# A change to a kernel

A Trainium2 kernel in raw Bass. Each change is traced through the code before it is run; then its result is given, and at the end why.

## The inputs

From the reference program:

~~~python
D_MODEL = 1024
BATCH = 1
SEQ = 512
DEPTH = 1
CHUNK = 64
EPS = 1e-6
NEG_INF = -1e30
SSD_EXPAND = 2
D_SSD = SSD_EXPAND * D_MODEL
SSD_HEAD_DIM = 64
SSD_HEADS = D_SSD // SSD_HEAD_DIM
SSD_GROUPS = 4
SSD_STATE = 128
CONV_K = 4
CONV_DIM = D_SSD + 2 * SSD_GROUPS * SSD_STATE
ATTN_HEAD_DIM = 64
ATTN_HEADS = D_MODEL // ATTN_HEAD_DIM
ATTN_KV_HEADS = 4
ROPE_DIM = ATTN_HEAD_DIM // 4
ROPE_THETA = 500000.0
IDX_HEADS = 8
IDX_DIM = 64
DSA_MAX_TOPK = 256
QBLOCK = 128
IN_SIZES = (D_SSD, CONV_DIM, SSD_HEADS,
            ATTN_HEADS * ATTN_HEAD_DIM, ATTN_KV_HEADS * ATTN_HEAD_DIM, ATTN_KV_HEADS * ATTN_HEAD_DIM,
            IDX_HEADS * IDX_DIM, IDX_DIM, IDX_HEADS,
            D_MODEL, D_MODEL)
IN_DIM = sum(IN_SIZES)
PEER_HEADS = 8
PEER_TOPK = 16
N_KEYS = 128
N_EXPERTS = N_KEYS * N_KEYS
PEER_DKEY = 128
PEER_BLOCK = 128
kernel_name = "hybrid_ssd_dsa_peer_adaln_block"
~~~

The reference program's inputs, by name, type and shape:

~~~text
x: float32 [1, 512, 1024]
c: float32 [1, 1024]
positions: int32 [1, 512]
w_ada: float32 [1, 1024, 6144]
b_ada: float32 [1, 6144]
g_norm1: float32 [1, 1024]
g_norm2: float32 [1, 1024]
w_in: float32 [1, 1024, 9320]
conv_w: float32 [1, 4, 3072]
conv_b: float32 [1, 3072]
dt_bias: float32 [1, 32]
a_log: float32 [1, 32]
d_skip: float32 [1, 32]
g_ssd: float32 [1, 2048]
q_norm_g: float32 [1, 64]
k_norm_g: float32 [1, 64]
w_ssd_br: float32 [1, 2048, 1024]
w_attn_br: float32 [1, 1024, 1024]
w_out: float32 [1, 1024, 1024]
w_peer_q: float32 [1, 1024, 1024]
peer_subkeys: float32 [1, 8, 2, 128, 64]
peer_u: float32 [1, 16384, 1024]
peer_v: float32 [1, 16384, 1024]
~~~

## The kernel

This version passes the check below. Parts that the changes do not touch are left out, as marked.

~~~python
from contextlib import ExitStack
import numpy as np
import concourse.bass as bass
from concourse import mybir
P = 128
T, D = 512, 1024
NT, NK = T // P, D // P
CHUNK = 64
EPS = 1e-6
NEG = -1e30
SSD_H, SSD_P, SSD_G, SSD_N = 32, 64, 4, 128
D_SSD = SSD_H * SSD_P
NY = D_SSD // P
NX = (D_SSD + 2 * SSD_G * SSD_N) // P
CONV_K = 4
AH, KVH, DH = 16, 4, 64
IH = 8
TOPK = 128
ROT = 8
ROPE_THETA = 500000.0
PH, PK, NKEYS = 8, 16, 128
C_Z, C_XBC, C_DT = 0, 2048, 5120
C_Q, C_K, C_QI, C_KI, C_G = 5152, 6176, 6688, 7200, 7272
NSMALL = SSD_H + 64 + IH
CW = 512
GT = 8
NG = NKEYS // GT
TC = 32
NTC = T // TC
TWO_PI = 2 * np.pi
# ... lines 31 to 33 left out
MAGIC = 12582912.0
PI_F = 3.1415925
class Steps:
    def __init__(self, eng, sem):
        self.eng, self.sem, self.n, self.off = eng, sem, 0, 0
    def __call__(self, ins):
        ins.then_inc(self.sem, 1)
        self.n += 1
        return ins
    def wait(self):
        self.eng.wait_ge(self.sem, self.n + self.off)
    def enter(self, i, per):
        self.start, self.per, self.off = self.n, per, i * per
    def leave(self, count):
        assert self.n - self.start == self.per, (self.n - self.start, self.per)
        self.n, self.off = self.start + self.per * count, 0
# ... lines 50 to 56 left out
        self.b1 = self.b0 + blocks
        self.p1 = self.p0 + blocks * (units - 1)
# ... lines 59 to 71 left out
def build(nc, A, stop=99):
    F, R, U32, I32 = mybir.dt.float32, mybir.dt.float32r, mybir.dt.uint32, mybir.dt.int32
    ALU, ACT, AX = mybir.AluOpType, mybir.ActivationFunctionType, mybir.AxisListType
    SMALL, QI, KV, Q, XBC, Z, GATES, BR_S, BR_A, OUT, PQ = sections()
    PU0 = PQ.u1
    BASE = 16512
    KB = 1024
    def at(name, shape, dt, kb):
        return nc.alloc_sbuf_tensor_at(name, shape, dt, offset=BASE + int(kb * KB))
    xT = at("xT", [P, NK, T], F, 0)
    hTh = at("hTh", [P, NK, T], R, 16)
    hTl = at("hTl", [P, NK, T], R, 32)
    raw = at("raw", [P, 4, 1024], F, 48)
    whi = at("whi", [P, 2, 1024], R, 64)
    wlo = at("wlo", [P, 2, 1024], R, 72)
# ... lines 87 to 96 left out
    iota = const("iota", [P, P])
# ... lines 98 to 121 left out
    R0 = 88
# ... lines 123 to 182 left out
    pqT = at("pqT", [P, PH, T], F, R0 + 32)
    skbd = at("skbd", [P, PH, 2, NKEYS], F, R0)
    sc = at("sc", [P, PH, 2, NKEYS], F, R0 + 8)
    cand = at("cand", [P, PH, PK, PK], F, R0 + 16)
    eqa = at("eqa", [P, PH, PK, PK], F, R0 + 24)
    v8 = at("v8", [P, PH, 2, PK], F, R0 + 48)
    i8 = at("i8", [P, PH, 2, PK], U32, R0 + 49)
    if8 = at("if8", [P, PH, 2, PK], F, R0 + 50)
    sv = at("sv", [P, PH, PK], F, R0 + 51)
    ci = at("ci", [P, PH, PK], U32, R0 + 51.5)
    cab = at("cab", [P, 2, PH, PK], U32, R0 + 52)
    cabf = at("cabf", [P, 2, PH, PK], F, R0 + 53)
    sel = at("sel", [P, 3, PH * PK], F, R0 + 54)
    gsm = at("gsm", [P, 2, PH], F, R0 + 55.5)
    selT = at("selT", [P, 3, T], F, R0 + 56)
    oh1 = at("oh1", [P, 8, P], F, R0 + 62)
    oh2 = at("oh2", [P, 8, P], F, R0 + 66)
    gst = at("gst", [P, 2, NKEYS, TC], F, R0 + 76)
    acc = at("acc", [P, NK, T], F, R0)
    ach = at("ach", [P, GT, T], R, R0 + 16)
    acl = at("acl", [P, GT, T], R, R0 + 32)
    gel = at("gel", [P, 2, T], F, R0 + 48)
    gac = at("gac", [P, 2, T], F, R0 + 52)
    gg = at("gg", [P, NTC, GT, TC], F, R0 + 60)
    z_d = nc.dram_tensor("z_scratch", (NT, P, D_SSD), F, kind="Internal").ap()
    g_d = nc.dram_tensor("gates_scratch", (16, P, T), F, kind="Internal").ap()
    acs_d = nc.dram_tensor("acs_scratch", (SSD_H, T), F, kind="Internal").ap()
    w_d = nc.dram_tensor("expert_gates_scratch", (NTC, P, NKEYS * TC), F, kind="Internal").ap()
    ctx = ExitStack()
    with ctx:
        bank = [ctx.enter_context(nc.psum_tensor(f"bank{i}", [P, 512], F)) for i in range(8)]
        def sem(name):
            return ctx.enter_context(nc.semaphore(name))
        raw_full = [sem(f"raw_full{i}") for i in range(4)]
# ... lines 217 to 219 left out
        hi_done, lo_done, unit_used = sem("hi_done"), sem("lo_done"), sem("unit_used")
        acc_done, acc_free = sem("acc_done"), sem("acc_free")
# ... lines 222 to 249 left out
        x1_done, sk_in, sc_done = sem("x1_done"), sem("sk_in"), sem("sc_done")
        sc_full, pk_done, sub_done = sem("sc_full"), sem("pk_done"), sem("sub_done")
        gexp_done, sel_ready, selT_tp = sem("gexp_done"), sem("sel_ready"), sem("selT_tp")
        selT_done, oh_made, w_done = sem("selT_done"), sem("oh_made"), sem("w_done")
        w_evac, up_done, gelu_done = sem("w_evac"), sem("up_done"), sem("gelu_done")
        gated, act_hi, act_ready = sem("gated"), sem("act_hi"), sem("act_ready")
        down_done, added, gg_in = sem("down_done"), sem("added"), sem("gg_in")
        out_made, out_done = sem("out_made"), sem("out_done")
        gate_in = [sem(f"gate_in{k}") for k in range(2)]
        w_out = [sem(f"w_out{k}") for k in range(2)]
        block = ctx.enter_context(nc.Block())
        def last_unit_waits(eng, s, b, j):
            if j == 1:
                if not (isinstance(b, int) and s.b0 + b == 0):
                    eng.wait_ge(acc_done, 4 * s.b0 + b * 4)
            else:
                n = s.p0 + b * (s.units - 1) + max(j - 1, 0)
                if not (isinstance(n, int) and n == 0):
                    eng.wait_ge(unit_used, n)
        def src_n(src):
            return int(np.prod(src.shape[1:]))
        def first_units(sp):
            sp.dma_start(raw[:, 0, 0:2 * NSMALL].rearrange("p (a c) -> p a c", a=2),
                         A["w_small"][0:256, :].rearrange("(a p) c -> p a c", a=2)).then_inc(raw_full[0], 16)
        def expert_free(eng, g, n):
            if n in (0, 1):
                if isinstance(g, int) and g == 0:
                    if n == 0:
                        eng.wait_ge(unit_used, PQ.p1)
                    else:
                        eng.wait_ge(acc_done, 4 * PQ.b1)
                else:
                    eng.wait_ge(down_done, g * GT + (n - 1))
            elif n < GT + 2:
                eng.wait_ge(up_done, g * GT + (n - 1))
            else:
                eng.wait_ge(down_done, g * GT + (n - GT - 1))
        BR_S_free0 = BR_S.b0 - Z.blocks - GATES.blocks
        h_pair = (hTh, hTl)
        def out_t(pe, i):
            pe.wait_ge(o_ready, 2 * i + 2)
            for b in range(2):
                if i:
                    pe.wait_ge(attn_ready, 2 * i)
                for f in range(4):
                    ins = pe.transpose(bank[1 + b][:, f * P:(f + 1) * P], otok[:, (4 * b + f) * P:(4 * b + f + 1) * P], ident[:])
                ins.then_inc(ot_done, 1)
        def picks_t(pe, i):
            pe.wait_ge(sel_ready, i + 1)
            if i:
                pe.wait_ge(selT_done, i)
            for e in range(3):
                ins = pe.transpose(bank[4][:, e * P:(e + 1) * P], sel[:, e], ident[:])
            ins.then_inc(selT_tp, 1)
        @block.sync
        def _(sp):
# ... lines 306 to 325 left out
            def load(src, s, b, j):
                u = s.u0 + j + b * s.units
                if not (isinstance(u, int) and u < 4):
                    sp.wait_ge(lo_done, u - 3)
                sp.dma_start(raw[:, j % 4, 0:src_n(src)]
                             .rearrange("p (a c) -> p a c", a=2), src).then_inc(raw_full[j % 4], 16)
            def unit_src(w, c0, n, j):
                return w[256 * j:256 * j + 256, c0:c0 + n].rearrange("(a p) c -> p a c", a=2)
# ... lines 334 to 353 left out
            with sp.Fori(0, NG) as g:
                for n, src in enumerate((A["U"], A["V"])):
                    for j in range(GT):
                        sp.wait_ge(lo_done, PU0 + 2 * GT * g + GT * n + j - 3)
                        sp.dma_start(raw[:, j % 4, :],
                                     src[bass.ds(g * GT + j, 1)].rearrange("o p n -> p (o n)")).then_inc(raw_full[j % 4], 16)
            for m in range(NK):
                sp.wait_ge(out_made, m + 1)
                sp.dma_start(A["out"][m * P:(m + 1) * P, :], xT[:, m, :]).then_inc(out_done, 16)
            sp.wait_ge(out_done, 16 * NK)
        @block.gpsimd
        def _(pool):
# ... lines 366 to 431 left out
            for half in range(2):
                pool.dma_start(skbd[64 * half:64 * half + 64, :, half, :],
                               skv[64 * half:64 * half + 64]).then_inc(sk_in, 16)
            with pool.Fori(0, NTC // 2) as c:
                for k in range(2):
                    pool.wait_ge(w_evac, 16 * c + 8 * k + 8)
                    pool.dma_start(w_d[bass.ds(c * 2 + k, 1)].rearrange("o p n -> p (o n)"),
                                   gst[:, k].rearrange("p e t -> p (e t)")).then_inc(w_out[k], 16)
            for k in range(2):
                pool.wait_ge(w_out[k], 16 * NTC // 2)
            wv = w_d.rearrange("c p (g n) -> p c g n", n=GT * TC)
            pool.dma_start(gg[:].rearrange("p c e t -> p c (e t)"), wv[:, :, 0, :]).then_inc(gg_in, 16)
            with pool.Fori(1, NG) as g:
                pool.wait_ge(gated, GT * g)
                pool.dma_start(gg[:].rearrange("p c e t -> p c (e t)"),
                               wv[:, :, bass.ds(g, 1), :].rearrange("p c o n -> p c (o n)")).then_inc(gg_in, 16)
            pool.wait_ge(gg_in, 16 * NG)
        @block.scalar
        def _(act):
# ... lines 451 to 665 left out
            for i in range(NT):
                for q in range(4):
                    act.wait_ge(sc_done, 4 * i + q + 1)
                    if i:
                        act.wait_ge(pk_done, i)
                    act.activation(sc[:, 2 * q:2 * q + 2].rearrange("p h a n -> p (h a n)"), bank[q][:],
                                   ACT.Copy).then_inc(sc_full, 1)
                act.wait_ge(sub_done, i + 1)
                act.activation(sv[:], sv[:], ACT.Exp).then_inc(gexp_done, 1)
                act.wait_ge(selT_tp, i + 1)
                act.activation(selT[:, :, i * P:(i + 1) * P],
                               bank[4][:, 0:3 * P].rearrange("p (a t) -> p a t", a=3), ACT.Copy).then_inc(selT_done, 1)
            def gate_evac(c, first):
                for k in range(2):
                    if not first:
                        act.wait_ge(w_out[k], c * 16)
                    for q in range(8):
                        n = 8 * k + q
                        act.wait_ge(w_done, c * 16 + (n + 1))
                        act.activation(gst[:, k, :, 4 * q:4 * q + 4].rearrange("p e t -> p t e"),
                                       bank[5 + n % 2][:].rearrange("p (t e) -> p t e", t=4),
                                       ACT.Copy).then_inc(w_evac, 1)
            gate_evac(0, True)
            with act.Fori(1, NTC // 2) as c:
                gate_evac(c, False)
            def expert_hi(g, n):
                act.wait_ge(raw_full[n % 4], 16 * (PU0 // 4 + n // 4 + 1) + g * 64)
                expert_free(act, g, n)
                act.activation(whi[:, n % 2], raw[:, n % 4], ACT.Copy).then_inc(hi_done, 1)
            def group(g, is_last):
                for n in range(2 * GT):
                    if n < 2 * GT - 1:
                        expert_hi(g, n + 1)
                    elif not is_last:
                        expert_hi(g + 1, 0)
                    if n < GT:
                        act.wait_ge(up_done, g * GT + (n + 1))
                        gd = g * GT + (n - 1)
                        if not (isinstance(gd, int) and gd <= 0):
                            act.wait_ge(gated, gd)
                        act.activation(gel[:, n % 2], bank[n % 2][:], ACT.Gelu).then_inc(gelu_done, 1)
                        act.wait_ge(gated, g * GT + (n + 1))
                        if not (isinstance(g, int) and g == 0):
                            act.wait_ge(down_done, g * GT)
                        act.activation(ach[:, n], gac[:, n % 2], ACT.Copy).then_inc(act_hi, 1)
            group(0, False)
            with act.Fori(1, NG - 1) as g:
                group(g, False)
            group(NG - 1, True)
        @block.vector
        def _(dve):
            step = Steps(dve, dve_step)
            def do(ins):
                step(ins)
                step.wait()
            def lo(s, b, j):
                dve.wait_ge(hi_done, s.u0 + j + 1 + b * s.units)
                n = 2 * NSMALL if s is SMALL else 1024
                dve.tensor_tensor(wlo[:, j % 2, 0:n], raw[:, j % 4, 0:n], whi[:, j % 2, 0:n].bitcast(F),
                                  ALU.subtract).then_inc(lo_done, 1)
# ... lines 726 to 962 left out
            def bc(x, n=SSD_P):
                return x.unsqueeze(2).to_broadcast([P, x.shape[1], n])
# ... lines 965 to 1090 left out
            dve.wait_ge(hi_done, PU0 + 1)
            dve.tensor_tensor(wlo[:, 0], raw[:, 0], whi[:, 0].bitcast(F), ALU.subtract).then_inc(lo_done, 1)
            for i in range(NT):
                dve.wait_ge(sc_full, 4 * i + 4)
                for h in range(PH):
                    for e in range(2):
                        row = sc[:, h, e]
# ... lines 1098 to 1104 left out
                dve.sem_inc(pk_done, 1)
# ... lines 1106 to 1139 left out
                dve.tensor_tensor(sel[:, 2].rearrange("p (h k) -> p h k", k=PK), sv[:],
                                  gsm[:, 1].unsqueeze(2).to_broadcast([P, PH, PK]), ALU.mult).then_inc(sel_ready, 1)
                dve.wait_ge(sel_ready, i + 1)
            dve.wait_ge(selT_done, NT)
            def onehots(c, first):
                sT = selT[:].rearrange("p a t -> p (a t)")
                for n in range(2 * TC):
                    r = n % 8
                    if n % 4 == 0 and not (first and n < 8):
                        dve.wait_ge(w_done, c * 16 + (n // 4 - 1))
                    t = c * 64 + n
                    step(dve.tensor_scalar(oh1[:, r], iota[:], sT[:, bass.ds(t, 1)],
                                           sT[:, bass.ds(t + 2 * T, 1)], ALU.is_equal, ALU.mult))
                    ins = dve.tensor_scalar(oh2[:, r], iota[:], sT[:, bass.ds(t + T, 1)], None, ALU.is_equal)
                    if n % 4 == 3:
                        ins.then_inc(oh_made, 1)
                    else:
                        step(ins)
# ... lines 1158 to 1160 left out
            step.n += (NTC // 2 - 2) * (2 * TC + 3 * TC // 2)
            do(dve.memset(acc[:], 0.0))
            def expert_lo(g, n):
                dve.wait_ge(hi_done, PU0 + n + 1 + g * (2 * GT))
                dve.tensor_tensor(wlo[:, n % 2], raw[:, n % 4], whi[:, n % 2].bitcast(F), ALU.subtract).then_inc(lo_done, 1)
            def group(g, is_last):
                for n in range(2 * GT):
                    if n < 2 * GT - 1:
                        expert_lo(g, n + 1)
                    elif not is_last:
                        expert_lo(g + 1, 0)
                    if n < GT:
                        if n == 0:
                            dve.wait_ge(gg_in, 16 + g * 16)
                        dve.wait_ge(gelu_done, g * GT + (n + 1))
                        if not (isinstance(g, int) and g == 0 and n < 2):
                            dve.wait_ge(act_ready, g * GT + (n - 1))
                        dve.tensor_tensor(gac[:, n % 2].rearrange("p (c t) -> p c t", t=TC),
                                          gel[:, n % 2].rearrange("p (c t) -> p c t", t=TC),
                                          gg[:, :, n, :], ALU.mult).then_inc(gated, 1)
                        dve.wait_ge(act_hi, g * GT + (n + 1))
                        dve.tensor_tensor(acl[:, n], gac[:, n % 2], ach[:, n].bitcast(F), ALU.subtract).then_inc(act_ready, 1)
                    else:
                        m = n - GT
                        dve.wait_ge(down_done, g * GT + (m + 1))
                        if not (isinstance(g, int) and g == 0):
                            dve.wait_ge(added, g * GT + (m - GT + 1))
                        dve.tensor_tensor(acc[:, m], acc[:, m], bank[2 + m % 2][:], ALU.add).then_inc(added, 1)
            group(0, False)
            with dve.Fori(1, NG - 1) as g:
                group(g, False)
            group(NG - 1, True)
            for m in range(NK):
                dve.wait_ge(added, GT * (NG - 1) + m + 1)
                dve.scalar_tensor_tensor(xT[:, m], acc[:, m], mod[:, 40 + m:41 + m], xT[:, m], ALU.mult,
                                         ALU.add).then_inc(out_made, 1)
        @block.tensor
        def _(pe):
# ... lines 1199 to 1401 left out
            pe.wait_ge(sk_in, 32)
            pe.wait_ge(acc_free, 4 * (PQ.b1 - 8))
            for i in range(NT):
                for q in range(4):
                    if i:
                        pe.wait_ge(sc_full, 4 * (i - 1) + q + 1)
                    for h in range(2):
                        hh = 2 * q + h
                        ins = pe.matmul(bank[q][:, 256 * h:256 * h + 256], pqT[:, hh, i * P:(i + 1) * P],
                                        skbd[:, hh].rearrange("p a n -> p (a n)"), start=True, stop=True)
                    ins.then_inc(sc_done, 1)
                if i:
                    picks_t(pe, i - 1)
            picks_t(pe, NT - 1)
            def gate_tiles(c, first):
                for n in range(16):
                    pe.wait_ge(oh_made, c * 16 + (n + 1))
                    if not (first and n < 2):
                        pe.wait_ge(w_evac, c * 16 + (n - 1))
                    for q in range(4):
                        r = (4 * n + q) % 8
                        ins = pe.matmul(bank[5 + n % 2][:, q * P:(q + 1) * P], oh2[:, r], oh1[:, r], start=True, stop=True)
                    ins.then_inc(w_done, 1)
            gate_tiles(0, True)
            with pe.Fori(1, NTC // 2) as c:
                gate_tiles(c, False)
            def group(g, first):
                for n in range(2 * GT):
                    pe.wait_ge(lo_done, PU0 + n + 1 + g * (2 * GT))
                    up = n < GT
                    o = bank[n % 2] if up else bank[2 + n % 2]
                    if up and not (first and n < 2):
                        pe.wait_ge(gelu_done, g * GT + (n - 1))
                    if not up and not (first and n < GT + 2):
                        pe.wait_ge(added, g * GT + (n - GT - 1))
                    for k in range(NK):
                        if n == GT:
                            pe.wait_ge(act_ready, g * GT + (k + 1))
                        wh, wl = whi[:, n % 2, k * P:(k + 1) * P], wlo[:, n % 2, k * P:(k + 1) * P]
                        xh, xl = (hTh[:, k], hTl[:, k]) if up else (ach[:, k], acl[:, k])
                        for q, (x, y) in enumerate(((wh, xh), (wh, xl), (wl, xh))):
                            ins = pe.matmul(o[:], x, y, start=(k == 0 and q == 0), stop=(k == NK - 1 and q == 2))
                    ins.then_inc(up_done if up else down_done, 1)
            group(0, True)
            with pe.Fori(1, NG) as g:
                group(g, False)
IN_NAMES = ("xT", "cT", "pos", "w_ada", "b_ada", "g1", "g2", "w_in", "w_small", "conv_w", "conv_b", "dt_bias",
# ... lines 1449 to 1467 left out
def kernel(**inputs):
# ... lines 1469 to 1472 left out
    aps = {n: nc.dram_tensor(n, arrays[n].shape, mybir.dt.from_np(arrays[n].dtype), kind="ExternalInput").ap()
           for n in IN_NAMES}
    aps["out"] = nc.dram_tensor("out", (D, T), mybir.dt.float32, kind="ExternalOutput").ap()
# ... lines 1476 to 1479 left out
~~~

## The check

Each version is built for the chip and then run in the instruction-level simulator with its race detector on. The run must end, and the outputs must be finite and agree with the reference within bounds. A version can fail by a data race, a semaphore race, a deadlock, NaN or inf, wrong values, a read of memory that it has not written, or a refusal by the build. The simulator fills memory that was never written with NaN and refuses most reads of bytes that still belong to an earlier tile.

## Change 1, to the kernel above

~~~diff
--- before.py
+++ after.py
@@ -27,6 +27,12 @@
 NG = NKEYS // GT
 TC = 32
 NTC = T // TC
+NUP = NKEYS
+ROUTE = 16
+GATE0 = NT * ROUTE
+GATE1 = GATE0 + 4
+TAIL0 = GATE1 + T // 16
+TAIL1 = TAIL0 + 16
 TWO_PI = 2 * np.pi
 C1 = 6.28125
 C2 = float(np.float32(int((TWO_PI - C1) * 2 ** 21) / 2 ** 21))
@@ -181,32 +187,34 @@
     hf2 = at("hf2", [P, NK, T], F, R0 + 16)
     rms2 = at("rms2", [P, 2, T], F, R0 + 64)
     pqT = at("pqT", [P, PH, T], F, R0 + 32)
-    skbd = at("skbd", [P, PH, 2, NKEYS], F, R0)
-    sc = at("sc", [P, PH, 2, NKEYS], F, R0 + 8)
-    cand = at("cand", [P, PH, PK, PK], F, R0 + 16)
-    eqa = at("eqa", [P, PH, PK, PK], F, R0 + 24)
-    v8 = at("v8", [P, PH, 2, PK], F, R0 + 48)
-    i8 = at("i8", [P, PH, 2, PK], U32, R0 + 49)
-    if8 = at("if8", [P, PH, 2, PK], F, R0 + 50)
-    sv = at("sv", [P, PH, PK], F, R0 + 51)
-    ci = at("ci", [P, PH, PK], U32, R0 + 51.5)
-    cab = at("cab", [P, 2, PH, PK], U32, R0 + 52)
-    cabf = at("cabf", [P, 2, PH, PK], F, R0 + 53)
-    sel = at("sel", [P, 3, PH * PK], F, R0 + 54)
-    gsm = at("gsm", [P, 2, PH], F, R0 + 55.5)
-    selT = at("selT", [P, 3, T], F, R0 + 56)
-    oh1 = at("oh1", [P, 8, P], F, R0 + 62)
-    oh2 = at("oh2", [P, 8, P], F, R0 + 66)
-    gst = at("gst", [P, 2, NKEYS, TC], F, R0 + 76)
+    sc = at("sc", [P, NT, PH, 2, NKEYS], F, R0)
+    skbd = at("skbd", [P, PH, 2, NKEYS], F, R0 + 48)
+    cand = at("cand", [P, PH, PK, PK], F, R0 + 56)
+    eqa = at("eqa", [P, PH, PK, PK], F, R0 + 64)
+    v8 = at("v8", [P, PH, 2, PK], F, R0 + 72)
+    i8 = at("i8", [P, PH, 2, PK], U32, R0 + 73)
+    if8 = at("if8", [P, PH, 2, PK], F, R0 + 74)
+    sv = at("sv", [P, PH, PK], F, R0 + 75)
+    ci = at("ci", [P, PH, PK], U32, R0 + 75.5)
+    cab = at("cab", [P, 2, PH, PK], U32, R0 + 76)
+    cabf = at("cabf", [P, 2, PH, PK], F, R0 + 77)
+    sel = at("sel", [P, 3, PH * PK], F, R0 + 78)
+    gsm = at("gsm", [P, 2, PH], F, R0 + 79.5)
+    oh1 = at("oh1", [P, 8, 2, P], R, R0 + 80)
+    oh2 = at("oh2", [P, 8, P], R, R0 + 88)
+    selT = at("selT", [P, 3, T], F, R0 + 92)
+    ghl = at("ghl", [P, 2, T], R, R0 + 98)
+    gst = at("gst", [P, 2, NKEYS, TC], F, R0 + 32)
     acc = at("acc", [P, NK, T], F, R0)
-    ach = at("ach", [P, GT, T], R, R0 + 16)
-    acl = at("acl", [P, GT, T], R, R0 + 32)
-    gel = at("gel", [P, 2, T], F, R0 + 48)
-    gac = at("gac", [P, 2, T], F, R0 + 52)
-    gg = at("gg", [P, NTC, GT, TC], F, R0 + 60)
+    ach = at("ach", [P, 2, GT, T], R, R0 + 16)
+    acl = at("acl", [P, 2, GT, T], R, R0 + 48)
+    ain = at("ain", [P, GT, T], F, R0 + 80)
+    gg = at("gg", [P, NTC, GT, TC], F, R0 + 96)
+    gel = at("gel", [P, 2, T], F, R0 + 112)
     z_d = nc.dram_tensor("z_scratch", (NT, P, D_SSD), F, kind="Internal").ap()
     g_d = nc.dram_tensor("gates_scratch", (16, P, T), F, kind="Internal").ap()
     acs_d = nc.dram_tensor("acs_scratch", (SSD_H, T), F, kind="Internal").ap()
+    a_d = nc.dram_tensor("activations_scratch", (NUP, P, T), F, kind="Internal").ap()
     w_d = nc.dram_tensor("expert_gates_scratch", (NTC, P, NKEYS * TC), F, kind="Internal").ap()
     ctx = ExitStack()
     with ctx:
@@ -248,15 +256,18 @@
         a_split_hi, a_split, gate_used = sem("a_split_hi"), sem("a_split"), sem("gate_used")
         mg_done, m_hi, m_split = sem("mg_done"), sem("m_hi"), sem("m_split")
         x1_done, sk_in, sc_done = sem("x1_done"), sem("sk_in"), sem("sc_done")
-        sc_full, pk_done, sub_done = sem("sc_full"), sem("pk_done"), sem("sub_done")
+        sc_full, sub_done = sem("sc_full"), sem("sub_done")
         gexp_done, sel_ready, selT_tp = sem("gexp_done"), sem("sel_ready"), sem("selT_tp")
         selT_done, oh_made, w_done = sem("selT_done"), sem("oh_made"), sem("w_done")
         w_evac, up_done, gelu_done = sem("w_evac"), sem("up_done"), sem("gelu_done")
         gated, act_hi, act_ready = sem("gated"), sem("act_hi"), sem("act_ready")
         down_done, added, gg_in = sem("down_done"), sem("added"), sem("gg_in")
+        up_split = sem("up_split")
+        ain_in, ghl_hi = sem("ain_in"), sem("ghl_hi")
         out_made, out_done = sem("out_made"), sem("out_done")
         gate_in = [sem(f"gate_in{k}") for k in range(2)]
         w_out = [sem(f"w_out{k}") for k in range(2)]
+        spilled = [sem(f"spilled{k}") for k in range(2)]
         block = ctx.enter_context(nc.Block())
         def last_unit_waits(eng, s, b, j):
             if j == 1:
@@ -271,19 +282,23 @@
         def first_units(sp):
             sp.dma_start(raw[:, 0, 0:2 * NSMALL].rearrange("p (a c) -> p a c", a=2),
                          A["w_small"][0:256, :].rearrange("(a p) c -> p a c", a=2)).then_inc(raw_full[0], 16)
-        def expert_free(eng, g, n):
-            if n in (0, 1):
-                if isinstance(g, int) and g == 0:
-                    if n == 0:
-                        eng.wait_ge(unit_used, PQ.p1)
-                    else:
-                        eng.wait_ge(acc_done, 4 * PQ.b1)
+        def expert_free(eng, n, r=0):
+            if isinstance(r, int) and n + r < 2:
+                if n + r == 0:
+                    eng.wait_ge(unit_used, PQ.p1)
                 else:
-                    eng.wait_ge(down_done, g * GT + (n - 1))
-            elif n < GT + 2:
-                eng.wait_ge(up_done, g * GT + (n - 1))
+                    eng.wait_ge(acc_done, 4 * PQ.b1)
             else:
-                eng.wait_ge(down_done, g * GT + (n - GT - 1))
+                eng.wait_ge(up_done, r + (n - 1))
+        def down_free(eng, n, r=0):
+            if isinstance(r, int) and n + r < 2:
+                eng.wait_ge(up_done, NUP - 1 + n + r)
+            else:
+                eng.wait_ge(down_done, r + (n - 1))
+        def picks_evac(i):
+            nc.scalar.wait_ge(selT_tp, i + 1)
+            nc.scalar.activation(selT[:, :, i * P:(i + 1) * P],
+                                 bank[4][:, 0:3 * P].rearrange("p (a t) -> p a t", a=3), ACT.Copy).then_inc(selT_done, 1)
         BR_S_free0 = BR_S.b0 - Z.blocks - GATES.blocks
         h_pair = (hTh, hTl)
         def out_t(pe, i):
@@ -351,12 +366,16 @@
                         load(cols[j][:, :, bass.ds(b, 1), :].rearrange("p a o c -> p a (o c)"), s, b, j)
             if stop <= 4:
                 return
-            with sp.Fori(0, NG) as g:
-                for n, src in enumerate((A["U"], A["V"])):
-                    for j in range(GT):
-                        sp.wait_ge(lo_done, PU0 + 2 * GT * g + GT * n + j - 3)
-                        sp.dma_start(raw[:, j % 4, :],
-                                     src[bass.ds(g * GT + j, 1)].rearrange("o p n -> p (o n)")).then_inc(raw_full[j % 4], 16)
+            for src, split, n0, last, n1 in ((A["U"], up_split, 0, lo_done, PU0), (A["V"], lo_done, PU0, up_split, NUP)):
+                four = src.rearrange("(c j) p n -> j c p n", j=4)
+                for j in range(4):
+                    sp.wait_ge(last, n1 + j - 3)
+                    sp.dma_start(raw[:, j, :], four[j][0]).then_inc(raw_full[j], 16)
+                with sp.Fori(1, NUP // 4) as c:
+                    for j in range(4):
+                        sp.wait_ge(split, c * 4 + (n0 + j - 3))
+                        sp.dma_start(raw[:, j, :], four[j][bass.ds(c, 1)].rearrange("o p n -> p (o n)")
+                                     ).then_inc(raw_full[j], 16)
             for m in range(NK):
                 sp.wait_ge(out_made, m + 1)
                 sp.dma_start(A["out"][m * P:(m + 1) * P, :], xT[:, m, :]).then_inc(out_done, 16)
@@ -432,20 +451,33 @@
             for half in range(2):
                 pool.dma_start(skbd[64 * half:64 * half + 64, :, half, :],
                                skv[64 * half:64 * half + 64]).then_inc(sk_in, 16)
-            with pool.Fori(0, NTC // 2) as c:
-                for k in range(2):
-                    pool.wait_ge(w_evac, 16 * c + 8 * k + 8)
-                    pool.dma_start(w_d[bass.ds(c * 2 + k, 1)].rearrange("o p n -> p (o n)"),
-                                   gst[:, k].rearrange("p e t -> p (e t)")).then_inc(w_out[k], 16)
+            pool.wait_ge(sk_in, 32)
+            def up_lo(n, r=0):
+                pool.wait_ge(hi_done, r + (PU0 + n + 1))
+                pool.tensor_tensor(wlo[:, n % 2], raw[:, n % 4], whi[:, n % 2].bitcast(F), ALU.subtract).then_inc(up_split, 1)
+            wv = w_d.rearrange("c p (g n) -> p c g n", n=GT * TC)
+            av = a_d.rearrange("(g e) p t -> g p e t", e=GT)
+            def load_group(g):
+                pool.dma_start(ain[:], av[bass.ds(g, 1)].rearrange("o p e t -> p (o e) t")).then_inc(ain_in, 16)
+                pool.dma_start(gg[:].rearrange("p c e t -> p c (e t)"),
+                               wv[:, :, bass.ds(g, 1), :].rearrange("p c o n -> p c (o n)")).then_inc(gg_in, 16)
+            with pool.Fori(0, TAIL0 + 8, 4) as r:
+                for j in range(4):
+                    up_lo(j, r)
             for k in range(2):
                 pool.wait_ge(w_out[k], 16 * NTC // 2)
-            wv = w_d.rearrange("c p (g n) -> p c g n", n=GT * TC)
-            pool.dma_start(gg[:].rearrange("p c e t -> p c (e t)"), wv[:, :, 0, :]).then_inc(gg_in, 16)
+                pool.wait_ge(spilled[k], 16 * GT // 2)
+            load_group(0)
+            with pool.Fori(TAIL0 + 8, NUP, 4) as r:
+                for j in range(4):
+                    up_lo(j, r)
+            for k in range(2):
+                pool.wait_ge(spilled[k], 16 * NUP // 2)
             with pool.Fori(1, NG) as g:
-                pool.wait_ge(gated, GT * g)
-                pool.dma_start(gg[:].rearrange("p c e t -> p c (e t)"),
-                               wv[:, :, bass.ds(g, 1), :].rearrange("p c o n -> p c (o n)")).then_inc(gg_in, 16)
+                pool.wait_ge(act_ready, g * GT)
+                load_group(g)
             pool.wait_ge(gg_in, 16 * NG)
+            pool.wait_ge(ain_in, 16 * NG)
         @block.scalar
         def _(act):
             step = Steps(act, act_step)
@@ -663,55 +695,96 @@
                     act.activation(pqT[:, 4 * b + t], bank[t][:], ACT.Copy).then_inc(acc_free, 1)
             if stop <= 4:
                 return
+            for n in range(4 * NT):
+                act.wait_ge(sc_done, n + 1)
+                act.activation(sc[:, n // 4, 2 * (n % 4):2 * (n % 4) + 2].rearrange("p h a n -> p (h a n)"),
+                               bank[2 + n % 2][:], ACT.Copy).then_inc(sc_full, 1)
+            av = a_d.rearrange("(c j) p t -> j c p t", j=4)
+            def up_hi(n, r=0):
+                act.wait_ge(raw_full[n % 4], 16 * (PU0 // 4 + n // 4 + 1) + r * 4)
+                expert_free(act, n, r)
+                act.activation(whi[:, n % 2], raw[:, n % 4], ACT.Copy).then_inc(hi_done, 1)
+            def down_hi(n, r=0):
+                act.wait_ge(raw_full[n % 4], 16 * ((PU0 + NUP) // 4 + n // 4 + 1) + r * 4)
+                down_free(act, n, r)
+                act.activation(whi[:, n % 2], raw[:, n % 4], ACT.Copy).then_inc(hi_done, 1)
+            def up_unit(n, c=0, is_last=False, first=False):
+                r = c * 4
+                if is_last:
+                    down_hi(0)
+                else:
+                    up_hi(n + 1, r)
+                act.wait_ge(up_done, r + (n + 1))
+                if not first:
+                    act.wait_ge(spilled[n % 2], 16 * (n // 2) + r * 8)
+                act.activation(gel[:, n % 2], bank[n % 2][:], ACT.Gelu).then_inc(gelu_done, 1)
+                act.wait_ge(gelu_done, r + (n + 1))
+                act.dma_start(av[n % 4][bass.ds(c + n // 4, 1)].rearrange("o p t -> p (o t)"), gel[:, n % 2]).then_inc(spilled[n % 2], 16)
+            def act_part(g, t, par):
+                act.wait_ge(gated, g * GT + (t + 1))
+                act.activation(ach[:, par, t], ain[:, t], ACT.Copy).then_inc(act_hi, 1)
             for i in range(NT):
-                for q in range(4):
-                    act.wait_ge(sc_done, 4 * i + q + 1)
-                    if i:
-                        act.wait_ge(pk_done, i)
-                    act.activation(sc[:, 2 * q:2 * q + 2].rearrange("p h a n -> p (h a n)"), bank[q][:],
-                                   ACT.Copy).then_inc(sc_full, 1)
+                if i == 0:
+                    for n in range(4):
+                        up_unit(n, first=n < 2)
+                with act.Fori(ROUTE // 4 * i + (1 if i == 0 else 0), ROUTE // 4 * (i + 1)) as c:
+                    for n in range(4):
+                        up_unit(n, c)
                 act.wait_ge(sub_done, i + 1)
                 act.activation(sv[:], sv[:], ACT.Exp).then_inc(gexp_done, 1)
-                act.wait_ge(selT_tp, i + 1)
-                act.activation(selT[:, :, i * P:(i + 1) * P],
-                               bank[4][:, 0:3 * P].rearrange("p (a t) -> p a t", a=3), ACT.Copy).then_inc(selT_done, 1)
-            def gate_evac(c, first):
-                for k in range(2):
-                    if not first:
-                        act.wait_ge(w_out[k], c * 16)
-                    for q in range(8):
-                        n = 8 * k + q
-                        act.wait_ge(w_done, c * 16 + (n + 1))
-                        act.activation(gst[:, k, :, 4 * q:4 * q + 4].rearrange("p e t -> p t e"),
-                                       bank[5 + n % 2][:].rearrange("p (t e) -> p t e", t=4),
-                                       ACT.Copy).then_inc(w_evac, 1)
-            gate_evac(0, True)
-            with act.Fori(1, NTC // 2) as c:
-                gate_evac(c, False)
-            def expert_hi(g, n):
-                act.wait_ge(raw_full[n % 4], 16 * (PU0 // 4 + n // 4 + 1) + g * 64)
-                expert_free(act, g, n)
-                act.activation(whi[:, n % 2], raw[:, n % 4], ACT.Copy).then_inc(hi_done, 1)
-            def group(g, is_last):
-                for n in range(2 * GT):
-                    if n < 2 * GT - 1:
-                        expert_hi(g, n + 1)
-                    elif not is_last:
-                        expert_hi(g + 1, 0)
-                    if n < GT:
-                        act.wait_ge(up_done, g * GT + (n + 1))
-                        gd = g * GT + (n - 1)
-                        if not (isinstance(gd, int) and gd <= 0):
-                            act.wait_ge(gated, gd)
-                        act.activation(gel[:, n % 2], bank[n % 2][:], ACT.Gelu).then_inc(gelu_done, 1)
-                        act.wait_ge(gated, g * GT + (n + 1))
-                        if not (isinstance(g, int) and g == 0):
+                if i:
+                    picks_evac(i - 1)
+            for n in range(4):
+                up_unit(GATE0 + n)
+            picks_evac(NT - 1)
+            act.activation(ghl[:, 0], selT[:, 2], ACT.Copy).then_inc(ghl_hi, 1)
+            def gate_evac(c, n, first):
+                k = n // 2
+                if n % 2 == 0 and not first:
+                    act.wait_ge(w_out[k], c * 16)
+                for q in range(4):
+                    act.wait_ge(w_done, c * 16 + (4 * n + q + 1))
+                    c0 = 16 * (n % 2) + 4 * q
+                    act.activation(gst[:, k, :, c0:c0 + 4].rearrange("p e t -> p t e"),
+                                   bank[5 + q % 2][:].rearrange("p (t e) -> p t e", t=4), ACT.Copy).then_inc(w_evac, 1)
+                if n % 2 == 1:
+                    act.wait_ge(w_evac, c * 16 + (4 * n + 4))
+                    act.dma_start(wpair[bass.ds(c, 1), k].rearrange("o p n -> p (o n)"),
+                                  gst[:, k].rearrange("p e t -> p (e t)")).then_inc(w_out[k], 16)
+            wpair = w_d.rearrange("(c k) p n -> c k p n", k=2)
+            for n in range(4):
+                up_unit(GATE1 + n)
+                gate_evac(0, n, True)
+            with act.Fori(1, (TAIL0 - GATE1) // 4) as c:
+                for n in range(4):
+                    up_unit(n, c + GATE1 // 4)
+                    gate_evac(c, n, False)
+            with act.Fori(TAIL0 // 4, TAIL1 // 4) as c:
+                for n in range(4):
+                    up_unit(n, c)
+            for t in range(GT):
+                act_part(0, t, 0)
+            with act.Fori(TAIL1 // 4, NUP // 4 - 1) as c:
+                for n in range(4):
+                    up_unit(n, c)
+            for n in range(4):
+                up_unit(NUP - 4 + n, 0, is_last=n == 3)
+            def down_group(g, par, first, is_last):
+                for m in range(GT):
+                    if not (is_last and m == GT - 1):
+                        down_hi(par * GT + m + 1, (g - par) * GT)
+                    if m >= 4 and not is_last:
+                        if m == 4 and not first:
                             act.wait_ge(down_done, g * GT)
-                        act.activation(ach[:, n], gac[:, n % 2], ACT.Copy).then_inc(act_hi, 1)
-            group(0, False)
-            with act.Fori(1, NG - 1) as g:
-                group(g, False)
-            group(NG - 1, True)
+                        for t in (2 * (m - 4), 2 * (m - 4) + 1):
+                            act_part(g + 1, t, 1 - par)
+            down_group(0, 0, True, False)
+            down_group(1, 1, False, False)
+            with act.Fori(2, NG - 2, 2) as g:
+                down_group(g, 0, False, False)
+                down_group(g + 1, 1, False, False)
+            down_group(NG - 2, 0, False, False)
+            down_group(NG - 1, 1, False, True)
         @block.vector
         def _(dve):
             step = Steps(dve, dve_step)
@@ -1088,13 +1161,11 @@
                     lo(PQ, 1, 0)
             if stop <= 4:
                 return
-            dve.wait_ge(hi_done, PU0 + 1)
-            dve.tensor_tensor(wlo[:, 0], raw[:, 0], whi[:, 0].bitcast(F), ALU.subtract).then_inc(lo_done, 1)
             for i in range(NT):
                 dve.wait_ge(sc_full, 4 * i + 4)
                 for h in range(PH):
                     for e in range(2):
-                        row = sc[:, h, e]
+                        row = sc[:, i, h, e]
                         do(dve.max(v8[:, h, e, 0:8], row))
                         step(dve.max_index(i8[:, h, e, 0:8], v8[:, h, e, 0:8], row))
                         step.wait()
@@ -1102,7 +1173,6 @@
                         do(dve.max(v8[:, h, e, 8:16], row))
                         step(dve.max_index(i8[:, h, e, 8:16], v8[:, h, e, 8:16], row))
                 step.wait()
-                dve.sem_inc(pk_done, 1)
                 step(dve.tensor_copy(if8[:], i8[:]))
                 for h in range(PH):
                     step(dve.tensor_tensor(cand[:, h], v8[:, h, 0].unsqueeze(2).to_broadcast([P, PK, PK]),
@@ -1140,17 +1210,20 @@
                 dve.tensor_tensor(sel[:, 2].rearrange("p (h k) -> p h k", k=PK), sv[:],
                                   gsm[:, 1].unsqueeze(2).to_broadcast([P, PH, PK]), ALU.mult).then_inc(sel_ready, 1)
                 dve.wait_ge(sel_ready, i + 1)
-            dve.wait_ge(selT_done, NT)
+            dve.wait_ge(ghl_hi, 1)
+            do(dve.tensor_tensor(ghl[:, 1], selT[:, 2], ghl[:, 0].bitcast(F), ALU.subtract))
             def onehots(c, first):
                 sT = selT[:].rearrange("p a t -> p (a t)")
+                gT = ghl[:].rearrange("p a t -> p (a t)").bitcast(F)
                 for n in range(2 * TC):
-                    r = n % 8
+                    q = n % 8
                     if n % 4 == 0 and not (first and n < 8):
                         dve.wait_ge(w_done, c * 16 + (n // 4 - 1))
                     t = c * 64 + n
-                    step(dve.tensor_scalar(oh1[:, r], iota[:], sT[:, bass.ds(t, 1)],
-                                           sT[:, bass.ds(t + 2 * T, 1)], ALU.is_equal, ALU.mult))
-                    ins = dve.tensor_scalar(oh2[:, r], iota[:], sT[:, bass.ds(t + T, 1)], None, ALU.is_equal)
+                    for e in range(2):
+                        step(dve.tensor_scalar(oh1[:, q, e], iota[:], sT[:, bass.ds(t, 1)],
+                                               gT[:, bass.ds(t + e * T, 1)], ALU.is_equal, ALU.mult))
+                    ins = dve.tensor_scalar(oh2[:, q], iota[:], sT[:, bass.ds(t + T, 1)], None, ALU.is_equal)
                     if n % 4 == 3:
                         ins.then_inc(oh_made, 1)
                     else:
@@ -1158,38 +1231,48 @@
             onehots(0, True)
             with dve.Fori(1, NTC // 2) as c:
                 onehots(c, False)
-            step.n += (NTC // 2 - 2) * (2 * TC + 3 * TC // 2)
+            step.n += (NTC // 2 - 2) * (2 * 2 * TC + 3 * TC // 2)
+            dve.wait_ge(w_done, T // 4)
             do(dve.memset(acc[:], 0.0))
-            def expert_lo(g, n):
-                dve.wait_ge(hi_done, PU0 + n + 1 + g * (2 * GT))
+            def gate_tiles(g, ts, par):
+                for t in ts:
+                    dve.tensor_tensor(ain[:, t].rearrange("p (c t) -> p c t", t=TC),
+                                      ain[:, t].rearrange("p (c t) -> p c t", t=TC), gg[:, :, t, :],
+                                      ALU.mult).then_inc(gated, 1)
+                for t in ts:
+                    dve.wait_ge(act_hi, g * GT + (t + 1))
+                    dve.tensor_tensor(acl[:, par, t], ain[:, t], ach[:, par, t].bitcast(F), ALU.subtract).then_inc(act_ready, 1)
+            for t in range(0, GT, 2):
+                if t == 0:
+                    dve.wait_ge(ain_in, 16)
+                    dve.wait_ge(gg_in, 16)
+                gate_tiles(0, (t, t + 1), 0)
+            def down_lo(n, r=0):
+                dve.wait_ge(hi_done, r + (PU0 + NUP + n + 1))
                 dve.tensor_tensor(wlo[:, n % 2], raw[:, n % 4], whi[:, n % 2].bitcast(F), ALU.subtract).then_inc(lo_done, 1)
-            def group(g, is_last):
-                for n in range(2 * GT):
-                    if n < 2 * GT - 1:
-                        expert_lo(g, n + 1)
-                    elif not is_last:
-                        expert_lo(g + 1, 0)
-                    if n < GT:
-                        if n == 0:
-                            dve.wait_ge(gg_in, 16 + g * 16)
-                        dve.wait_ge(gelu_done, g * GT + (n + 1))
-                        if not (isinstance(g, int) and g == 0 and n < 2):
-                            dve.wait_ge(act_ready, g * GT + (n - 1))
-                        dve.tensor_tensor(gac[:, n % 2].rearrange("p (c t) -> p c t", t=TC),
-                                          gel[:, n % 2].rearrange("p (c t) -> p c t", t=TC),
-                                          gg[:, :, n, :], ALU.mult).then_inc(gated, 1)
-                        dve.wait_ge(act_hi, g * GT + (n + 1))
-                        dve.tensor_tensor(acl[:, n], gac[:, n % 2], ach[:, n].bitcast(F), ALU.subtract).then_inc(act_ready, 1)
-                    else:
-                        m = n - GT
-                        dve.wait_ge(down_done, g * GT + (m + 1))
-                        if not (isinstance(g, int) and g == 0):
-                            dve.wait_ge(added, g * GT + (m - GT + 1))
-                        dve.tensor_tensor(acc[:, m], acc[:, m], bank[2 + m % 2][:], ALU.add).then_inc(added, 1)
-            group(0, False)
-            with dve.Fori(1, NG - 1) as g:
-                group(g, False)
-            group(NG - 1, True)
+            def down_group(g, par, first, is_last):
+                for m in range(GT):
+                    if not (is_last and m == GT - 1):
+                        down_lo(par * GT + m + 1, (g - par) * GT)
+                    if m >= 4 and not is_last:
+                        if m == 4:
+                            dve.wait_ge(ain_in, 16 * (2) + g * 16)
+                            dve.wait_ge(gg_in, 16 * (2) + g * 16)
+                            if not first:
+                                dve.wait_ge(down_done, g * GT)
+                        gate_tiles(g + 1, (2 * (m - 4), 2 * (m - 4) + 1), 1 - par)
+                    dve.wait_ge(down_done, g * GT + (m + 1))
+                    if not first:
+                        dve.wait_ge(added, g * GT + (m - GT + 1))
+                    dve.tensor_tensor(acc[:, m], acc[:, m], bank[2 + m % 2][:], ALU.add).then_inc(added, 1)
+            down_lo(0)
+            down_group(0, 0, True, False)
+            down_group(1, 1, False, False)
+            with dve.Fori(2, NG - 2, 2) as g:
+                down_group(g, 0, False, False)
+                down_group(g + 1, 1, False, False)
+            down_group(NG - 2, 0, False, False)
+            down_group(NG - 1, 1, False, True)
             for m in range(NK):
                 dve.wait_ge(added, GT * (NG - 1) + m + 1)
                 dve.scalar_tensor_tensor(xT[:, m], acc[:, m], mod[:, 40 + m:41 + m], xT[:, m], ALU.mult,
@@ -1401,50 +1484,76 @@
                 return
             pe.wait_ge(sk_in, 32)
             pe.wait_ge(acc_free, 4 * (PQ.b1 - 8))
+            for n in range(4 * NT):
+                i = n // 4
+                if n >= 2:
+                    pe.wait_ge(sc_full, n - 1)
+                for h in range(2):
+                    hh = 2 * (n % 4) + h
+                    ins = pe.matmul(bank[2 + n % 2][:, 256 * h:256 * h + 256], pqT[:, hh, i * P:(i + 1) * P],
+                                    skbd[:, hh].rearrange("p a n -> p (a n)"), start=True, stop=True)
+                ins.then_inc(sc_done, 1)
+            def three_pass(o, slot, xh, xl, wait=None):
+                for k in range(NK):
+                    if wait:
+                        wait(k)
+                    wh, wl = whi[:, slot, k * P:(k + 1) * P], wlo[:, slot, k * P:(k + 1) * P]
+                    for q, (x, y) in enumerate(((wh, xh(k)), (wh, xl(k)), (wl, xh(k)))):
+                        ins = pe.matmul(o[:], x, y, start=(k == 0 and q == 0), stop=(k == NK - 1 and q == 2))
+                return ins
+            def up_unit(n, r=0, first=False):
+                pe.wait_ge(up_split, r + (n + 1))
+                if not first:
+                    pe.wait_ge(gelu_done, r + (n - 1))
+                three_pass(bank[n % 2], n % 2, lambda k: hTh[:, k], lambda k: hTl[:, k]).then_inc(up_done, 1)
+            def gate_banks(c, n, first):
+                for q in range(4):
+                    pe.wait_ge(oh_made, c * 16 + (4 * n + q + 1))
+                    if not (first and n == 0 and q < 2):
+                        pe.wait_ge(w_evac, c * 16 + (4 * n + q - 1))
+                    for k in range(4):
+                        s = (4 * q + k) % 8
+                        for e in range(2):
+                            ins = pe.matmul(bank[5 + q % 2][:, k * P:(k + 1) * P], oh2[:, s], oh1[:, s, e],
+                                            start=(e == 0), stop=(e == 1))
+                    ins.then_inc(w_done, 1)
             for i in range(NT):
-                for q in range(4):
-                    if i:
-                        pe.wait_ge(sc_full, 4 * (i - 1) + q + 1)
-                    for h in range(2):
-                        hh = 2 * q + h
-                        ins = pe.matmul(bank[q][:, 256 * h:256 * h + 256], pqT[:, hh, i * P:(i + 1) * P],
-                                        skbd[:, hh].rearrange("p a n -> p (a n)"), start=True, stop=True)
-                    ins.then_inc(sc_done, 1)
+                if i == 0:
+                    for n in range(4):
+                        up_unit(n, first=n < 2)
+                with pe.Fori(ROUTE * i + (4 if i == 0 else 0), ROUTE * (i + 1), 4) as r:
+                    for n in range(4):
+                        up_unit(n, r)
                 if i:
                     picks_t(pe, i - 1)
+            for n in range(4):
+                up_unit(GATE0 + n)
             picks_t(pe, NT - 1)
-            def gate_tiles(c, first):
-                for n in range(16):
-                    pe.wait_ge(oh_made, c * 16 + (n + 1))
-                    if not (first and n < 2):
-                        pe.wait_ge(w_evac, c * 16 + (n - 1))
-                    for q in range(4):
-                        r = (4 * n + q) % 8
-                        ins = pe.matmul(bank[5 + n % 2][:, q * P:(q + 1) * P], oh2[:, r], oh1[:, r], start=True, stop=True)
-                    ins.then_inc(w_done, 1)
-            gate_tiles(0, True)
-            with pe.Fori(1, NTC // 2) as c:
-                gate_tiles(c, False)
-            def group(g, first):
-                for n in range(2 * GT):
-                    pe.wait_ge(lo_done, PU0 + n + 1 + g * (2 * GT))
-                    up = n < GT
-                    o = bank[n % 2] if up else bank[2 + n % 2]
-                    if up and not (first and n < 2):
-                        pe.wait_ge(gelu_done, g * GT + (n - 1))
-                    if not up and not (first and n < GT + 2):
-                        pe.wait_ge(added, g * GT + (n - GT - 1))
-                    for k in range(NK):
-                        if n == GT:
-                            pe.wait_ge(act_ready, g * GT + (k + 1))
-                        wh, wl = whi[:, n % 2, k * P:(k + 1) * P], wlo[:, n % 2, k * P:(k + 1) * P]
-                        xh, xl = (hTh[:, k], hTl[:, k]) if up else (ach[:, k], acl[:, k])
-                        for q, (x, y) in enumerate(((wh, xh), (wh, xl), (wl, xh))):
-                            ins = pe.matmul(o[:], x, y, start=(k == 0 and q == 0), stop=(k == NK - 1 and q == 2))
-                    ins.then_inc(up_done if up else down_done, 1)
-            group(0, True)
-            with pe.Fori(1, NG) as g:
-                group(g, False)
+            for n in range(4):
+                up_unit(GATE1 + n)
+                gate_banks(0, n, True)
+            with pe.Fori(1, (TAIL0 - GATE1) // 4) as c:
+                for n in range(4):
+                    up_unit(n, c * 4 + GATE1)
+                    gate_banks(c, n, False)
+            with pe.Fori(TAIL0, NUP, 4) as r:
+                for n in range(4):
+                    up_unit(n, r)
+            def down_group(g, par, first):
+                for m in range(GT):
+                    pe.wait_ge(lo_done, g * GT + (PU0 + m + 1))
+                    if first and m < 2:
+                        pe.wait_ge(sc_full, 4 * NT)
+                    else:
+                        pe.wait_ge(added, g * GT + (m - 1))
+                    three_pass(bank[2 + m % 2], m % 2, lambda k: ach[:, par, k], lambda k: acl[:, par, k],
+                               (lambda k: pe.wait_ge(act_ready, g * GT + (k + 1))) if m == 0 else None
+                               ).then_inc(down_done, 1)
+            down_group(0, 0, True)
+            down_group(1, 1, False)
+            with pe.Fori(2, NG, 2) as g:
+                down_group(g, 0, False)
+                down_group(g + 1, 1, False)
 IN_NAMES = ("xT", "cT", "pos", "w_ada", "b_ada", "g1", "g2", "w_in", "w_small", "conv_w", "conv_b", "dt_bias",
             "a_log", "d_skip", "g_ssd", "q_g", "k_g", "w_ssd_br", "w_attn_br", "w_out", "w_peer_q", "subkeys", "U", "V")
 def lay_out(inp):
~~~

### Trace

1. The diff, hunk by hunk.
 - Constants: NUP=128, ROUTE=16, GATE0=64, GATE1=68, TAIL0=100, TAIL1=116.
 - SBUF map from R0: `sc` 0-32, `skbd` 48-56, `cand`/`eqa` 56-72, small arrays 72-79.5, `oh1` 80-88, `oh2` 88-92, `selT` 92-98, `ghl` 98-102, `gst` 32-64. Later tenants: `acc` 0-16, `ach` 16-48, `acl` 48-80, `ain` 80-96, `gg` 96-112, `gel` 112-116. New DRAM `a_d`.
 - Semaphores: `pk_done` goes; `up_split`, `ain_in`, `ghl_hi`, `spilled[2]` arrive.
 - Helpers: `expert_free` changes, `down_free` and `picks_evac` are new.
 - sync: all U units first, then all V units.
 - gpsimd: subtracts for U units (`up_lo`), `load_group` of `ain` and `gg`.
 - scalar: score copies into `sc`, up units with spills, routing, `ghl`, gate evacuation and its DMA, down groups.
 - vector: `pk_done` and the `selT_done` wait go; `ghl[:, 1]`, two `oh1` one-hots per token, `gate_tiles`, `down_lo`.
 - tensor: scores in banks 2/3, up units in 0/1, picks in 4, gates in 5/6, down in 2/3.

2. Space. The highest end among the changed tensors is 16512 + (88+116)*1024 = 225408 bytes, 3968 bytes below 229376. `gel` is 2*512*4 = 4 KiB, so it ends at R0+116 as counted. It fits.

3. Raw slots. U, first four: `sp.wait_ge(last, n1 + j - 3)` gives lo_done PU0-3..PU0, the previous user of slot j. Middle trip c=10, j=2: up_split >= 39 means unit 38, the previous user of slot 2, is split. V starts at up_split >= 125..128. V at c=31, j=3: lo_done >= PU0+124, that is down unit 123, the previous user of slot 3. Thresholds in `up_hi` (16*(PU0//4+n//4+1)+4r) and `down_hi` match 16 per slot use.

4. Who makes `whi` for unit 0? `up_unit(0)` issues `up_hi(1)`. Unit 0 was also absent from the old printed expert code, so it lies in the left-out lines. If a left-out line calls `expert_free(act, 0, 0)`, both signatures take the same branch. No change is visible there.

5. wlo/whi slots. `up_hi(n)` waits up_done >= n-1, so unit n-2 on that slot is finished; `up_lo` runs after that hi_done. Down units 0 and 1 wait up_done 127 and 128; unit 5 waits down_done 4. These are the preceding users of the slots. The subtract is SBUF to SBUF on GpSimd, which may touch SBUF.

6. Unit counts on scalar: 0..3, then c=1..3, then 4i..4i+3 up to 63; 64..67; 68..71; c=1..7 at 72..99; 100..115; 116..123; 124..127. Tensor runs the same ranges with the same interleaving. Pool trips are 27 and 5, 128 units in all. The unit before the pool stop is 107, which scalar reaches without `load_group(0)`; the scalar part that needs `ain` follows unit 115. No cycle there.

7. Spills. Unit U waits spilled[U%2] >= 16*(U//2): unit 2 waits 16, unit 70 waits 560. Only one DMA per semaphore is in flight, so 16 counts are not mixed. `act.wait_ge(gelu_done, r + (n + 1))` precedes the DMA that reads `gel`. Pool waits 64 on both before `load_group(0)` (units 0..7) and 1024 before later groups.

8. `load_group(0)` overwrites `oh1`, `oh2`, `selT`, `ghl`. Pool waits w_out[k] >= 128, which follows all w_evac, hence all w_done and oh_made. All readers of those bytes have finished. Later groups wait act_ready g*8, after both reads of `ain` and the multiply that reads `gg`.

9. `gst` over `pqT`, `skbd`, `cand`: written after w_done, which follows the score matmuls and the vector routing through oh_made. `acl` and `ach` over `gst`: written after gated, through ain_in, through the pool's w_out waits. `skbd` at its new place meets tenants in left-out lines; not judged.

10. Gates. `oh1` and `oh2` are float32r, written by vector. Each k block opens with `start=(e == 0)` and closes at e=1 before the next block. The Trainium skill says `first_mm` clears bits and not data, so finished columns survive. Step bookkeeping: 128 + 48 per trip equals 2*2*TC + 3*TC//2 = 176.

11. Down groups. Group 0, m=4: vector waits ain_in 32, which needs act_ready 8 and all spills; available. Group 1, m=4 refills parity 0 after down_done 8. PE unit g=1, m=0 waits added 7, unit 6 on bank 2. Last: act_part stops through `is_last`, 128 units end with n=16 omitted. Counts close.

12. Routing on scalar: exp(i) now precedes `picks_evac(i-1)`. Does vector wait selT_done or selT_tp before sub_done? That lies in left-out lines 1106 to 1139, so a cycle cannot be shown; with selT_tp PE's `picks_t(i-1)` depends only on earlier units and sel_ready.

13. The new `ghl` read. The scalar lines in order are `picks_evac(NT - 1)`, which issues `nc.scalar.activation(selT[:, :, i * P:(i + 1) * P], ...).then_inc(selT_done, 1)` for columns 384..511, and then `act.activation(ghl[:, 0], selT[:, 2], ACT.Copy).then_inc(ghl_hi, 1)`. Does anything hold the second until the first has written? Quarters 0..2: PE's `picks_t(i)` waits selT_done i, and scalar waits selT_tp i+1, so quarters 0, 1, 2 are ordered by selT_tp 4. The last quarter is signalled by selT_done 4. Scalar waits selT_done nowhere in the printed code, and no other wait stands between the two instructions.

14. Is issue order on ScalarE enough? The Trainium skill's Vector page reports stale reads between consecutive instructions on one engine with no semaphore, a ScalarE accumulator result used as the next instruction's scale among them, and that a same-engine read-after-write is treated as needing one. Strict FIFO is the queue's order, not visibility of the write. The kernel's own style agrees: vector uses `do`, waits sel_ready after its own `sel` write, and waits `added` on its own `acc`. The 128 columns `selT[:, 2, 384:512]` are therefore read unordered.

15. Consequence elsewhere: vector's `dve.wait_ge(selT_done, NT)` is also removed, and `ghl_hi` is the only signal issued after the last quarter's write that it sees before it reads `selT[:, 2]` and goes on to read `selT` in `onehots`. The last quarter's write is ordered with those reads only if the scalar copy itself was ordered after it, which step 13 denies. Same root.

16. Weighing. The unwaited scalar read of the last quarter of `selT` exists on every schedule and comes before the gates are built. The other candidate, a cycle through an unseen selT wait, rests on lines not printed. The forecast is that the race detector reports a read of `selT` unordered with its write.

Verdict before the run: it fails with a data race (chance of passing: 16 in 100).

### Result

The version failed with a data race.

~~~text
RaceCondition: Single-core race (core 0)
READ(selT_159) without proper synchronization with prior op WRITE(selT_159) which is Activation instruction #742, but this READ is only synchronized with Activation instructions through #740.
Prior Instruction I-2594 : ACT Activation wait:S[selT_tp]>=4 out=[dt.float32@selT_159_set+384:[[1536, 128], [512, 3], [1, 128]]] in=[dt.float32@bank4_set:[[512, 128], [1, 384]], 0, 1, 0] func=ActivationFunctionType.Copy  update:S[selT_done]++1
Current Instruction I-2595 : ACT Activation out=[dt.float32r@ghl_160_set:[[1024, 128], [1, 512]]] in=[dt.float32@selT_159_set+1024:[[1536, 128], [1, 512]], 0, 1, 0] func=ActivationFunctionType.Copy  update:S[ghl_hi]++1
~~~

## Trying a fix

Step 13 found this fault. I-2594 is picks_evac(NT - 1), signalling selT_done; I-2595 is the ghl[:, 0] copy, with no wait. Columns 384..511 of selT[:, 2] are the unordered overlap. ScalarE must wait for selT_done to reach 4.

~~~diff
--- before.py
+++ after.py
@@ -738,4 +738,5 @@
                 up_unit(GATE0 + n)
             picks_evac(NT - 1)
+            act.wait_ge(selT_done, NT)
             act.activation(ghl[:, 0], selT[:, 2], ACT.Copy).then_inc(ghl_hi, 1)
             def gate_evac(c, n, first):
~~~

The four picks_evac calls raise selT_done to exactly NT = 4, all before the new wait, so it adds no cycle. ghl_hi then also carries the order of the selT writes to VectorE, whose own selT_done wait was removed. The run stopped at this copy, so the gate, spill and down phases are untested; a second fault in their overlaid memory or counts is the main risk. Chance of passing: 77 in 100.

The patched version passed the check.

The run confirms that one wait suffices in the simulator; the patched version was not run on a chip. It cures the fault and keeps the whole change, giving up only a start of the `ghl` copy before the last `selT` write ends. No other printed place needs mending. The forecast calls the "spill" phase untested, but scalar issues the spills of units 0 to 67 before this copy.

## Why change 1 failed

The deciding rule, that program order on one engine does not order a write with a later read, comes from the message and from the Trainium skill's Vector page. Before the change, scalar never read `selT`; vector did, behind `dve.wait_ge(selT_done, NT)`. What a chip would return here was not run. The stale reads measured on that page are of a scalar operand and of the tail of a tile, while the `ghl` copy reads 384 older columns first.

The trace in hindsight. Step 13 decided the case. Two statements on the way do not stand, and neither touches the verdict. Step 12 says that `picks_t(i-1)` depends only on earlier units and `sel_ready`; from i = 2 on it also waits `selT_done` i-1, a wait that step 13 itself uses. That increment comes from `picks_evac(i-2)`, which scalar issues one iteration earlier, so no cycle follows.

The other is step 15's "only if". In the passing kernel PE reads `oh1` behind `oh_made` alone, which a later vector instruction increments, and the detector accepts it. An increment by a later compute instruction of one engine thus covers that engine's earlier compute writes for another engine, so `ghl_hi` would probably cover the last `selT` write for vector even without the repair.

The recounts agree: 225408 bytes as the highest end among the changed tensors, 3968 below 229376, `spilled` thresholds 16, 560 and 1024, 27 and 5 pool trips, 176 steps, and `added` 7 at group 1. Steps 4, 9 and 12 rested on left-out lines and said so; the pass of the patched version settles, for the simulator, that no cycle comes from step 12's order and that step 9's map holds.

To carry over. When a change moves the first read of a buffer onto the engine that writes it, check that an explicit drain of this engine stands between them or that this engine waits on an increment made by the last write, as the removed wait on the old reader did, or by a later instruction whose completion covers that write.
